# A change to a kernel

A Trainium2 kernel in Tile for eight cores. Each change is traced through the code before it is run; then its result is given, and at the end why.

## The inputs

From the reference program:

~~~python
D_MODEL = 1024
BATCH = 1
SEQ = 512
DEPTH = 2
POOL_WIDTH = 256
POOL_GROUPS = 4
POOL_GROUP_DIM = POOL_WIDTH // POOL_GROUPS
POOL_WINDOWS = (2, 4, 8, 16)
ATTN_HEADS = 4
ATTN_QK_DIM = 64
ATTN_V_DIM = 2 * ATTN_QK_DIM
ATTN_QK_WIDTH = ATTN_HEADS * 2 * ATTN_QK_DIM
ATTN_WIDTH = ATTN_HEADS * ATTN_V_DIM
Q_BLOCK = 128
LRU_WIDTH = 256
LRU_BLOCKS = 4
LRU_BLOCK_DIM = LRU_WIDTH // LRU_BLOCKS
LRU_CONV_WIDTH = 4
LRU_C = 8.0
LRU_DIRECTIONS = 2
N_BRANCH = 3
D_FF = 2816
NORM_EPS = 1e-6
SUBLN_EPS = 1e-5
IN_SPLITS = (POOL_WIDTH, ATTN_QK_WIDTH, ATTN_QK_WIDTH, ATTN_WIDTH, LRU_WIDTH, LRU_WIDTH, N_BRANCH * D_MODEL)
IN_WIDTH = 256 + 512 + 512 + 512 + 256 + 256 + 3 * 1024
kernel_name = "hybrid_pool_diffattn_rglru_encoder"
_first_inputs = setup_float32
_narrow_inputs = setup_float32
~~~

The reference program's inputs, by name, type and shape, before any split over the cores:

~~~text
x: bfloat16 [1, 512, 1024]
ffn1_norm: bfloat16 [2, 1024]
ffn1_w_in: bfloat16 [2, 1024, 5632]
ffn1_w_out: bfloat16 [2, 2816, 1024]
mix_norm: bfloat16 [2, 1024]
w_in: bfloat16 [2, 1024, 5376]
pool_w: bfloat16 [2, 4, 64, 64]
pool_scale: bfloat16 [2, 256]
attn_lambda: bfloat16 [2, 4, 64]
attn_subln: bfloat16 [2, 128]
lru_conv_w: bfloat16 [2, 4, 256]
lru_conv_b: bfloat16 [2, 256]
lru_w_a: bfloat16 [2, 2, 4, 64, 64]
lru_b_a: bfloat16 [2, 2, 256]
lru_w_x: bfloat16 [2, 2, 4, 64, 64]
lru_b_x: bfloat16 [2, 2, 256]
lru_lambda: bfloat16 [2, 2, 256]
w_branch_pool: bfloat16 [2, 256, 1024]
w_branch_attn: bfloat16 [2, 512, 1024]
w_branch_lru: bfloat16 [2, 256, 1024]
merge_bias: bfloat16 [2, 3, 1024]
w_out: bfloat16 [2, 1024, 1024]
ffn2_norm: bfloat16 [2, 1024]
ffn2_w_in: bfloat16 [2, 1024, 5632]
ffn2_w_out: bfloat16 [2, 2816, 1024]
final_norm: bfloat16 [1024]
~~~

## The kernel

This version passes the check below. Parts that the changes do not touch are left out, as marked.

~~~python
import math
import numpy as np
import concourse.bass as bass
from concourse import mybir
AF = mybir.ActivationFunctionType
OP = mybir.AluOpType
AX = mybir.AxisListType
BF = mybir.dt.bfloat16
F32 = mybir.dt.float32
I32 = mybir.dt.int32
GROUPS = [list(range(8))]
ALL8 = ("core_a", "core_b", "hbm")
PAIR4 = ("core_a", "core_b")
D, S, F, L = 1024, 512, 2816, 2
# ... lines 15 to 33 left out
def _consts():
    q = np.arange(S)
    dist = np.abs(q[:, None] - q[None, :]).astype(np.float32)
    bias = np.zeros((8, 128, 2, S), np.float32)
# ... lines 38 to 40 left out
        bias[c] = rows.reshape(2, 128, S).transpose(1, 0, 2)
    band = np.zeros((4, 128, 4, S), np.float32)
# ... lines 43 to 48 left out
        band[g] = m.reshape(4, 128, S).transpose(1, 0, 2)
# ... lines 50 to 62 left out
def kernel(tc, ins, outs):
# ... lines 64 to 87 left out
    ):
        def pst(shape=(128, 512), dt=F32, name="ps"):
            return pp.tile(list(shape), dt, name=name, tag="ps")
        def dma(o, i, eng=None):
            return (eng or nc.sync).dma_start(out=o, in_=i)
        def gated(anchor, fns):
            for k, fn in enumerate(fns):
                r = fn()
                if k == 0 and anchor is not None:
                    tc.add_manual_dep(
                        r.ins, anchor.ins.name,
                        mybir.DependencyInfo(mybir.DependencyClass.Sync, mybir.DependencyReason.DATA),
                        reason="paced load")
        W = {}
        def ffn_loads(key, l):
            wi = fp.tile([128, 8, 2, FC], BF, name=f"wi_{key}{l}", tag="wi")
            wo = fp.tile([128, 3, D], BF, name=f"wo_{key}{l}", tag="wo")
            W[key, l] = (wi, wo)
            src = ins[f"{key}_w_in"][l].rearrange("(t p) f -> p t f", p=128)
            ws = ins[f"{key}_w_out"][l]
            fns = []
            for u in range(2):
                for c in range(2):
                    fns.append(lambda c=c, u=u: dma(wi[:, 4 * c:4 * c + 4, u, :],
                                                    src[:, 4 * c:4 * c + 4, bass.ds(pid * FC + F * u, FC)]))
            fns.append(lambda: dma(wo[:, 0:2, :], ws[0:256, :].rearrange("(t p) d -> p t d", p=128)))
            fns.append(lambda: dma(wo[:96, 2, :], ws[256:352, :]))
            return fns
        def mix_loads(l):
# ... lines 117 to 122 left out
            ba = wp.tile([128, 4, 128], BF, name=f"ba{l}")
            bl = wp.tile([128, 8, 128], BF, name=f"bl{l}")
            wom = wp.tile([128, D], BF, name=f"wom{l}")
# ... lines 126 to 134 left out
            gate = [lambda b=b: dma(wg[:, :, b, :], w[:, :, bass.ds(pid * 128 + 2304 + 1024 * b, 128)])
# ... lines 136 to 143 left out
        for h in range(2):
            dma(xrow[32 * h:32 * h + 32, :], ins["x"][0, bass.ds(pid * 32 + 256 * h, 32), :])
        ident = wp.tile([128, 128], BF, name="ident")
        dma(ident[:], ident_d[:, :], nc.scalar)
        gr = wp.tile([16, 128], BF, name="gr")
        gr2 = wp.tile([40, 128], BF, name="gr2")
        dma(gr[0:16], ins["ffn1_norm"].rearrange("l (t p) -> (l t) p", p=128), nc.scalar)
        ones = wp.tile([128, 128], BF, name="ones")
        nc.vector.memset(ones[:], 1.0 / D)
        pr = wp.tile([32, 128], BF, name="pr")
# ... lines 154 to 172 stand in the diff
        bpr = wp.tile([64, 2, 4, 128], BF, name="bpr")
        for l in range(L):
            dma(pw[:, l], ins["pool_w"][l].rearrange("g c d -> c g d"))
            dma(bpr[:, l], ins["w_branch_pool"][l].rearrange("(g c) d -> c g d", g=4))
        dma(gr2[0:16], ins["mix_norm"].rearrange("l (t p) -> (l t) p", p=128))
        dma(gr2[16:32], ins["ffn2_norm"].rearrange("l (t p) -> (l t) p", p=128))
        dma(gr2[32:40], ins["final_norm"].rearrange("(t p) -> t p", p=128))
        dma(sel[:], sel_d[bass.ds(par, 1)].rearrange("o c d -> (o c) d"))
        fold = wp.tile([64, 32], BF, name="fold")
        dma(fold[:], fold_d[:, :])
# ... lines 183 to 185 left out
        bias = wp.tile([128, 2, S], mybir.dt.float16, name="bias")
        band = wp.tile([128, 4, S], BF, name="band")
# ... lines 188 to 191 left out
        def newton_rsqrt(v, n, tag, iters=2):
            y = ap.tile([128, n], F32, name=f"ny{tag}", tag=f"ny{tag}")
            t = ap.tile([128, n], F32, name=f"nt{tag}", tag=f"nt{tag}")
            nc.vector.tensor_scalar(y[:].bitcast(I32), v.bitcast(I32), -0.5, float(0x5F3759DF),
                                    op0=OP.mult, op1=OP.add)
            yield
            for _ in range(iters):
                nc.vector.tensor_tensor(t[:], y[:], y[:], op=OP.mult)
                yield
                nc.vector.scalar_tensor_tensor(t[:], t[:], -0.5, v, op0=OP.mult, op1=OP.mult)
                yield
                nc.vector.scalar_tensor_tensor(y[:], t[:], 1.5, y[:], op0=OP.add, op1=OP.mult)
                yield
            return y
# ... lines 206 to 208 left out
        last = {}
# ... lines 210 to 212 left out
        def sum_sq(sq):
            ss = sp.tile([128, 64], F32, name="ss", tag="ss")
# ... lines 215 to 218 left out
        def gtiles(h):
            return ([bp.tile([128, 8, 128], BF, name=f"ag{h}{k}", tag=f"ag{h}{k}") for k in range(2)],
                    bp.tile([128, 8, 32], F32, name=f"rs{h}", tag=f"rs{h}"))
        def outs_of(gt):
            return [gt[0][0][:], gt[0][1][:], gt[1][:]]
        def send_x(cc, s, gt, k, xg):
            inc = cc.remote_dma_broadcast_einops(gt[0][k][:], xg[:].rearrange("p t i -> p (t i)"),
                                                 remote_sem=cc.sems[s + k], repeat="R p f -> S p R f")
            cc.wait_inc(cc.sems[s + k], inc, acquire=[gt[0][k][:]])
        def send_r(cc, s, gt, y):
            inc = cc.remote_dma_broadcast_einops(gt[1][:], y, remote_sem=cc.sems[s + 2],
                                                 repeat="R p f -> S p R f")
            cc.wait_inc(cc.sems[s + 2], inc, acquire=[gt[1][:]])
# ... lines 232 to 237 left out
        def exchange(dst, src, stream, **kw):
            with tc.collective(replica_groups=GROUPS, shared_outs=[dst], sems=1, stream=stream) as cc:
                (recv,) = cc.sems
                inc = cc.remote_dma_broadcast_einops(dst, src, remote_sem=recv, **kw)
                cc.wait_inc(recv, inc, acquire=[dst])
        def rtiles(h):
            return [bp.tile([128, 8, 128], BF, name=f"rv{h}{k}", tag=f"rv{h}{k}") for k in range(2)]
        def block(outs_, stream):
            return tc.collective(replica_groups=GROUPS, shared_outs=outs_, sems=len(outs_), stream=stream)
        def send_p(cc, s, r, sa, k):
            inc = cc.remote_dma_broadcast_einops(r[k][:], sa[k][:].rearrange("p s t i -> p s (t i)"),
                                                 remote_sem=cc.sems[s + k], rearrange="R p S f -> S p R f")
            cc.wait_inc(cc.sems[s + k], inc, acquire=[r[k][:]])
        def srcs(h):
            return [bp.tile([128, 8, 4, 32], BF, name=f"sr{h}{k}", tag=f"sr{h}{k}") for k in range(2)]
        def evac(sa, ps, dp, scale):
            o = sa[dp // 2][:, :, 2 * (dp % 2):2 * (dp % 2) + 2, :].rearrange("p s j i -> p j s i")
            i = ps[:].rearrange("p (j s i) -> p j s i", j=2, i=32)
            if dp % 2 == 0:
                r = nc.scalar.activation(o, i, AF.Copy, scale=scale)
# ... lines 258 to 264 stand in the diff
                gt = gtiles(h)
                ctx = block(outs_of(gt), f"s{h}")
                cc = ctx.__enter__()
            xn = ap.tile([128, 8, 32], F32, name=f"x{h}", tag=f"x{h}")
            res["x"] = xn
# ... lines 270 to 288 stand in the diff
                    xg = bp.tile([128, 4, 32], BF, name=f"xg{h}{k}", tag=f"xg{h}{k}")
# ... lines 290 to 302 stand in the diff
                res["xn"] = xo
            else:
                send_r(cc, s, gt, y[:])
                res["g"] = G(gt)
# ... lines 307 to 312 stand in the diff
                    return
        def weave(p, q):
            live = [p, q]
            while live:
                for z in list(live):
                    try:
                        next(z)
                    except StopIteration:
                        live.remove(z)
        def ffn(h, g, key, l, res):
            wi, wo = W[key, l]
            hT = ap.tile([128, 3, 256], BF, name=f"hT{h}", tag=f"hT{h}")
            def mm(ps, u, o, n):
                for t in range(8):
                    last["mm"] = nc.tensor.matmul(ps[:n, :256], lhsT=wi[:, t, u, o:o + n], rhs=g[t],
                                                  start=(t == 0), stop=(t == 7))
            def act(ft, n, pg, pu):
                gt = ap.tile([128, 256], F32, name="gt", tag="gt")
# ... lines 331 to 350 left out
            next(a1)
            p2 = pst(), pst()
            mm(p2[0], 0, 256, 96)
            yield
            run(a1)
            mm(p2[1], 1, 256, 96)
            yield
            run(act(2, 96, *p2))
# ... lines 359 to 368 stand in the diff
                for dp in range(4):
                    for j in range(2):
                        dt = 2 * dp + j
                        nc.tensor.matmul(po[dp][:, 256 * j:256 * j + 256],
                                         lhsT=wo[:96, 2, 128 * dt:128 * dt + 128], rhs=hT[:96, 2],
                                         start=False, stop=True, skip_group_check=True)
                    evac(sa, po[dp], dp, 0.5)
                    if dp % 2:
                        send_p(cc, 0, r, sa, dp // 2)
            res["r"] = r
# ... lines 379 to 381 left out
        def prep():
            pt = pst((128, 32), BF, "pt")
            nc.tensor.transpose(pt[:], pr[:], ident[:32, :32])
            pv = wp.tile([128, 32], F32, name="pv")
# ... lines 386 to 390 left out
            nc.vector.tensor_scalar(t[0][:], lam, -1.0, None, op0=OP.mult)
            lpr = mp.tile([128, 4, 64], F32, name="lpr")
            sm = mp.tile([128, 4], F32, name="lsm")
            for k in range(4):
                nc.vector.tensor_tensor(lpr[:, k], al[:, k // 2, 2 * (k % 2)], al[:, k // 2, 2 * (k % 2) + 1],
                                        op=OP.mult)
            nc.vector.tensor_tensor(t[1][:], t[0][:], lam, op=OP.min)
            nc.vector.tensor_reduce(sm[:], lpr[:], axis=AX.X, op=OP.add)
            nc.scalar.activation(t[2][:], t[1][:], AF.Exp)
            ex = mp.tile([128, 4], F32, name="lex")
# ... lines 401 to 406 stand in the diff
                for g in range(4):
                    nc.tensor.transpose(pt2[:, g], pw[:, l, g], ident[:64, :64])
                pq = mp.tile([64, 8, 96], BF, name=f"pwT{l}")
                nc.gpsimd.memset(pq[:, :, 32:64], 0.0)
                v = pt2[:].rearrange("p g (c i) -> p (g c) i", c=2)
                nc.vector.tensor_copy(pq[:, :, 0:32], v)
                nc.vector.tensor_copy(pq[:, :, 64:96], v)
                pwT.append(pq)
            pc = pst()
            nc.tensor.matmul(pc[:, 0:2], lhsT=sel[:], rhs=pvb[0:64, :], start=True, stop=True)
            dg = wp.tile([64, 8, 128], BF, name="dg")
            bps = [mp.tile([64, 4, 128], BF, name=f"bps{l}") for l in range(L)]
            for l in range(L):
                for j in range(4 * l, 4 * l + 4):
# ... lines 421 to 430 stand in the diff
            for l in range(L):
                nc.vector.tensor_scalar(sub[:, l:l + 1], pv[:, l:l + 1], 1.0 - LAM0[l], None, op0=OP.mult)
            nlam = wp.tile([128, 2], F32, name="nlam")
            for l in range(L):
                nc.vector.tensor_tensor(nlam[:, l:l + 1], ex[:, 2 * l + 1:2 * l + 2], ex[:, 2 * l:2 * l + 1],
                                        op=OP.subtract)
            for l in range(L):
                nc.vector.tensor_scalar(nlam[:, l:l + 1], nlam[:, l:l + 1], -LAM0[l], None, op0=OP.add)
            nc.vector.tensor_scalar(t[5][:], t[3][:], -1.0, None, op0=OP.add)
# ... lines 440 to 448 left out
            sc = wp.tile([64, 2, 2], F32, name="spc")
# ... lines 450 to 455 left out
            for l in range(L):
# ... lines 457 to 464 left out
                P[l] = dict(nlam=nlam[:, l:l + 1], sp=[sc[:, i, l:l + 1] for i in range(2)],
# ... lines 466 to 469 left out
            yield
        def mixer(l, g0, x, r1, res, pace):
            w, p = W["mix", l], P[l]
            g = [g0, None]
            LX = mp.tile([64, 515], BF, name="LX")
# ... lines 475 to 480 stand in the diff
            PT = mp.tile([32, S], BF, name="PT")
            VP = mp.tile([128, 4, 160], BF, name="VP")
            TG = mp.tile([128, 3, S], F32, name="TG")
            XF = mp.tile([128, S], BF, name="XF")
            tr = mp.tile([64, S], F32, name="tr")
            ti = mp.tile([64, S], F32, name="ti")
            aa = mp.tile([64, S], F32, name="aa")
            th = mp.tile([64, S], F32, name="lth")
            hs = mp.tile([64, S], BF, name="hs")
            BL = mp.tile([128, 256], BF, name="BL")
            def add1_mul(eng, o, i0, i1):
                if eng is nc.vector:
                    eng.scalar_tensor_tensor(o, i0, 1.0, i1, op0=OP.add, op1=OP.mult)
                else:
                    eng.tensor_scalar(o, i0, 1.0, None, op0=OP.add)
                    eng.tensor_tensor(o, o, i1, op=OP.mult)
            def proj(h, wt):
                ps = pst()
                for t in range(8):
                    last["mm"] = nc.tensor.matmul(ps[:, :256], lhsT=w[wt][:, t, :], rhs=g[h][t],
                                                  start=(t == 0), stop=(t == 7))
                return ps
            def mulr(h, o, ps, a=0, b=128, sc=None):
                if sc is None:
                    nc.vector.tensor_tensor(o, ps[a:b, :256], g[h].rs[a:b], op=OP.mult)
# ... lines 506 to 512 stand in the diff
            def vt_evac(h, ps):
                vt = ap.tile([128, 256], BF, name="vt", tag="vt")
                mulr(h, vt[:], ps)
                return vt
            def vp_build(h, vt):
                pv = pst((128, 2, 160), BF, "pvt")
                for st in range(2):
                    nc.tensor.transpose(pv[:, st, 0:128], vt[:, 128 * st:128 * st + 128], ident[:])
                    nc.tensor.transpose(pv[:, st, 128:160], PT[:, 256 * h + 128 * st:256 * h + 128 * st + 128],
                                        ident[:32, :32])
                nc.vector.tensor_copy(VP[:, 2 * h:2 * h + 2], pv[:])
            def gate(h, b, ps=None, o=0):
                ps = ps or pst()
                for t in range(8):
                    nc.tensor.matmul(ps[:, o:o + 256], lhsT=w["wg"][:, t, b, :], rhs=g[h][t],
                                     start=(t == 0), stop=(t == 7))
                return ps
            def gate_mul(h, b, ps, o=0):
                nc.vector.tensor_tensor(TG[:, b, 256 * h:256 * h + 256], ps[:, o:o + 256], g[h].rs, op=OP.mult)
            def gate_act(h, b):
# ... lines 533 to 546 stand in the diff
                ps = pst()
                for j in range(4):
                    nc.tensor.matmul(ps[:, :c1 - c0], lhsT=p["dg"][:, j], rhs=LX[:, c0 + j:c1 + j],
                                     start=(j == 0), stop=(j == 3))
                nc.scalar.activation(XF[:, c0:c1], ps[:, :c1 - c0], AF.Identity, bias=p["cb"])
            def lru_gate(k):
                c0, c1 = COL[k]
                ps = pst()
# ... lines 555 to 561 left out
            def lru_i(k, eng):
                c0, c1 = COL[k]
                add1_mul(eng, ti[:, c0:c1], ti[:, c0:c1], XF[0:64, c0:c1])
            def lru_y(k, eng):
                c0, c1 = COL[k]
                eng.tensor_tensor(tr[:, c0:c1], aa[:, c0:c1], aa[:, c0:c1], op=OP.mult)
                add1_mul(eng, tr[:, c0:c1], tr[:, c0:c1], th[:, c0:c1])
            def lru_sq(k):
                c0, c1 = COL[k]
                nc.scalar.activation(th[:, c0:c1], tr[:, c0:c1], AF.Sqrt, scale=0.25)
            def lru_u(k, eng):
                c0, c1 = COL[k]
                eng.tensor_tensor(ti[:, c0:c1], ti[:, c0:c1], th[:, c0:c1], op=OP.mult)
            def scan_f(k):
                c0, c1 = COL[k]
                nc.vector.tensor_tensor_scan(hs[0:32, c0:c1], aa[0:32, c0:c1], ti[0:32, c0:c1],
                                             0.0 if k == 0 else hs[0:32, c0 - 1:c0], op0=OP.mult, op1=OP.add)
            pres = {}
            po1 = post(1, r1, x[1], ("mx", l), pres)
            pl = proj(0, "wl")
# ... lines 582 to 617 stand in the diff
            QT = mp.tile([128, 256], BF, name="QT")
            nc.vector.tensor_copy(QT[:], QF[:, bass.ds(vpar, 256)])
            conv(1)
            Ex, dgs, pss = {}, {}, {}
            def score(qt):
                for m in range(2):
                    ps = pst()
                    nc.tensor.matmul(ps[:], lhsT=QT[64 * m:64 * m + 64, 128 * qt:128 * qt + 128],
                                     rhs=KT[64 * m:64 * m + 64, :], start=True, stop=True)
                    pss[qt, m] = ps
            score(0)
            lru_gate(1)
# ... lines 630 to 641 stand in the diff
                Ex[qt, m] = e, su
            def diag(qt, m):
                e, su = Ex[qt, m]
                rc = mp.tile([128, 1], F32, name=f"rc{qt}{m}")
                nc.vector.reciprocal(rc[:], su[:])
                if m == 1:
                    nc.vector.tensor_tensor(rc[:], rc[:], p["nlam"], op=OP.mult)
                d = mp.tile([128, 128], BF, name=f"dgm{qt}{m}")
                nc.vector.tensor_scalar(d[:], ident[:], rc[:], None, op0=OP.mult)
# ... lines 651 to 677 stand in the diff
                    for m in range(2):
                        nc.tensor.matmul(ps[:, 128 * kt:128 * kt + 128],
                                         lhsT=Ex[qt, m][0][:, 128 * kt:128 * kt + 128], rhs=dgs[qt, m][:],
                                         start=(m == 0), stop=(m == 1))
                wt = ap.tile([128, S], BF, name="wt", tag="wt")
# ... lines 683 to 686 left out
            pa = None
            drs = []
            def att_v(qt, wt):
                po = pst()
                for kt in range(4):
                    nc.tensor.matmul(po[:, :128], lhsT=wt[:, 128 * kt:128 * kt + 128], rhs=VP[:, kt, 0:128],
                                     start=(kt == 0), stop=(kt == 3))
                jk = ap.tile([128, 128], BF, name="jk", tag="jk")
                nc.scalar.activation(jk[:], po[:, :128], AF.Square, accum_out=vs[:, qt:qt + 1])
                nc.scalar.activation(vs[:, qt:qt + 1], vs[:, qt:qt + 1], AF.Sqrt, bias=epst[:], scale=1.0 / 128)
                return po
            def att_n(qt, po):
                nc.vector.tensor_copy(oa[:, qt], po[:, :128])
                y = ap.tile([128, 1], F32, name="ry", tag="ry")
                nc.vector.reciprocal(y[:], vs[:, qt:qt + 1])
# ... lines 702 to 737 stand in the diff
            bctx.__exit__(None, None, None)
            pace(2)
# ... lines 740 to 755 stand in the diff
                    nc.tensor.matmul(ys[h][0][:, :256], lhsT=p["wpl"][a:a + 32, R], rhs=bla[a:a + 32, R, :],
# ... lines 757 to 792 stand in the diff
            for _ in f:
                pass
        x, g = [None, None], [None, None]
        gts = [gtiles(h) for h in range(2)]
        with block([o for gt in gts for o in outs_of(gt)], "b") as cc:
            pgt = pst((128, 16), BF, "pgt")
            nc.tensor.transpose(pgt[:], gr[0:16], ident[:16, :16])
            nc.vector.tensor_copy(gains[:, 0:16], pgt[:])
            pxt = pst((128, 8, 64), BF, "pxt")
            for t in range(8):
                nc.tensor.transpose(pxt[:, t, :], xrow[:, 128 * t:128 * t + 128], ident[:64, :64])
            sq = bp.tile([128, 8, 64], BF, name="sqi")
            nc.scalar.activation(sq[:], pxt[:], AF.Square)
            for h in range(2):
                for k in range(2):
                    a, b = 4 * k, 4 * k + 4
                    xg = bp.tile([128, 4, 32], BF, name=f"xg{h}{k}", tag=f"xg{h}{k}")
                    last["xg"] = nc.vector.tensor_tensor(xg[:], pxt[:, a:b, 32 * h:32 * h + 32],
                                                         gain_bc(("f1", 0), a, b), op=OP.mult)
# ... lines 812 to 817 stand in the diff
            try:
                while True:
                    next(ng)
            except StopIteration as e:
                y = e.value
            for h in range(2):
                send_r(cc, 3 * h, gts[h], y[:, 32 * h:32 * h + 32])
# ... lines 825 to 827 left out
        def unit(h, g, key, l, pend=None, hooks=()):
            res = {}
# ... lines 830 to 847 left out
            if pend:
                until(pend, "R")
            run(f)
            return res["r"]
        mix = {0: mix_loads(0)}
        pp_ = prep()
        next(pp_)
        for l in range(L):
            last_l = l + 1 == L
# ... lines 857 to 863 stand in the diff
                x[1], g[1] = pres["x"], pres["g"]
                gated(last["evac"], mix[1][1])
            q0 = {}
            r1 = unit(1, g[1], "ffn1", l, post(0, r0, x[0], ("mx", l), q0))
            x[0], g[0] = q0["x"], q0["g"]
            def pace(k, l=l):
                if k == 0:
                    if l == 0:
                        gated(last["mm"], mix[0][1][2:] + const_loads[:1])
                    else:
# ... lines 874 to 882 stand in the diff
            q0, q1 = {}, {}
            gts = [gtiles(h) for h in range(2)]
            with block([o for gt in gts for o in outs_of(gt)], "b") as cc:
                a, b = (post(h, mres["r"][h], x[h], ("f2", l), q, cc, 3 * h, gts[h])
# ... lines 887 to 893 stand in the diff
                loads = ffn_loads("ffn1", 1)
                gated(last["xg"], loads[:3])
                mix[1] = mix_loads(1)
            r0 = unit(0, g[0], "ffn2", l)
            if not last_l:
                gated(last["evac"], loads[3:])
            q0, q1 = {}, {}
            nk = ("fin", 0) if last_l else ("f1", l + 1)
            r1 = unit(1, g[1], "ffn2", l, post(0, r0, x[0], nk, q0))
            x[0], g[0] = q0["x"], q0.get("g")
# ... lines 904 to 910 stand in the diff
                for t in range(2):
                    nc.tensor.transpose(po[32 * q:32 * q + 32, t, :], xn[:, 2 * q + t, :], ident[:],
                                        tile_position=(0, 32 * q))
            ob = mp.tile([128, 256], BF, name=f"ob{h}")
            nc.vector.tensor_copy(ob[:], po[:].rearrange("p t i -> p (t i)"))
            og = mp.tile([128, 8, 256], BF, name=f"og{h}", tag=("bla", "ata")[h])
            exchange(og[:], ob[:], f"s{h}", repeat="R p f -> S p R f")
# ... lines 918 to 924 left out
~~~

## The check

Each version is built for the chip and then run in the instruction-level simulator with its race detector on. The run must end, and the outputs must be finite and agree with the reference within bounds. A version can fail by a data race, a semaphore race, a deadlock, NaN or inf, wrong values, a read of memory that it has not written, or a refusal by the build. The simulator fills memory that was never written with NaN and refuses most reads of bytes that still belong to an earlier tile. Tile gives a tile its slot at its first write; tiles of one tag take their slots in the order in which the code first writes them, while other ready work may be reordered; a deadlock over slots is found when the kernel is built.

## Change 1, to the kernel above

~~~diff
--- before.py
+++ after.py
@@ -154,19 +154,21 @@
         nc.vector.memset(pr[:], 0.0)
         epst = wp.tile([128, 1], F32, name="epst")
         nc.vector.memset(epst[:], 1e-5)
+        epsn = wp.tile([128, 1], F32, name="epsn")
+        nc.vector.memset(epsn[:], 1e-6)
+        dmy = wp.tile([128, 1], F32, name="dmy")
         dma(pr[14:16, 0:64], ins["lru_lambda"].rearrange("l a b -> l (a b)"), nc.scalar)
         al = wp.tile([128, 2, 4, 64], BF, name="al")
         dma(al[:], ins["attn_lambda"][:, :, :].unsqueeze(0).to_broadcast([128, 2, 4, 64]), nc.scalar)
         dma(pr[0:2], ins["attn_subln"][:, :], nc.scalar)
         dma(pr[2:10, 0:64], ins["lru_conv_w"].rearrange("l j c -> (l j) c"), nc.scalar)
         dma(pr[10:12, 0:64], ins["lru_conv_b"][:, :], nc.scalar)
+        dma(pr[12:14, 0:64], ins["lru_b_a"].rearrange("l a b -> l (a b)"), nc.scalar)
+        dma(pr[12:14, 64:128], ins["lru_b_x"].rearrange("l a b -> l (a b)"), nc.scalar)
         fw = ffn_loads("ffn1", 0)
-        gated(None, fw[:2])
-        dma(pr[12:14, 0:64], ins["lru_b_a"].rearrange("l a b -> l (a b)"))
-        dma(pr[12:14, 64:128], ins["lru_b_x"].rearrange("l a b -> l (a b)"))
+        gated(None, fw[:4])
         dma(pr[16:24, 0:64], ins["pool_scale"].rearrange("l (g c) -> (l g) c", g=4))
         dma(pr[24:30], ins["merge_bias"].rearrange("l b d -> (l b) d"))
-        gated(None, fw[2:4])
         sel = wp.tile([64, 128], BF, name="sel")
         pw = wp.tile([64, 2, 4, 64], BF, name="pw")
         lw = wp.tile([128, 2, 4, 32], BF, name="lw")
@@ -258,7 +260,7 @@
             else:
                 r = nc.vector.tensor_scalar(o, i, scale, None, op0=OP.mult)
             last["evac"] = r
-        def post(h, r, x, gkey, res, cc=None, s=0, gt=None):
+        def post(h, r, x, gkey, res, cc=None, s=0, gt=None, quick=False):
             fin = gkey[0] == "fin"
             ctx = None
             if not fin and cc is None:
@@ -270,19 +272,19 @@
             sq = bp.tile([128, 8, 32], BF, name=f"sq{h}", tag=f"sq{h}")
             if fin:
                 xf32 = bp.tile([128, 8, 32], F32, name=f"xf{h}", tag=f"xf{h}")
-            for k in range(2):
+            s1 = [bp.tile([128, 4, 128], BF, name=f"s1{h}{k}", tag=f"s1{h}{k}") for k in range(2)]
+            s2 = [bp.tile([128, 2, 128], BF, name=f"s2{h}{k}", tag=f"s2{h}{k}") for k in range(2)]
+            xa = [bp.tile([128, 128], F32, name=f"xa{h}{k}", tag=f"xa{h}{k}") for k in range(2)]
+            def piece(k):
                 a, b = 4 * k, 4 * k + 4
-                s1 = bp.tile([128, 4, 128], BF, name=f"s1{h}", tag=f"s1{h}")
-                nc.vector.tensor_tensor(s1[:], r[k][:, 0:4], r[k][:, 4:8], op=OP.add)
-                yield None
-                s2 = bp.tile([128, 2, 128], BF, name=f"s2{h}", tag=f"s2{h}")
-                nc.vector.tensor_tensor(s2[:], s1[:, 0:2], s1[:, 2:4], op=OP.add)
-                yield None
-                xa = bp.tile([128, 128], F32, name=f"xa{h}", tag=f"xa{h}")
-                nc.vector.tensor_tensor(xa[:], s2[:, 0], x[:, a:b].rearrange("p t i -> p (t i)"), op=OP.add)
-                yield None
-                nc.vector.tensor_tensor(xn[:, a:b].rearrange("p t i -> p (t i)"), s2[:, 1], xa[:], op=OP.add)
-                yield None
+                nc.vector.tensor_tensor(s1[k][:], r[k][:, 0:4], r[k][:, 4:8], op=OP.add)
+                yield
+                nc.vector.tensor_tensor(s2[k][:], s1[k][:, 0:2], s1[k][:, 2:4], op=OP.add)
+                yield
+                nc.vector.tensor_tensor(xa[k][:], s2[k][:, 0], x[:, a:b].rearrange("p t i -> p (t i)"), op=OP.add)
+                yield
+                nc.vector.tensor_tensor(xn[:, a:b].rearrange("p t i -> p (t i)"), s2[k][:, 1], xa[k][:], op=OP.add)
+                yield
                 if fin:
                     nc.vector.tensor_tensor(xf32[:, a:b], xn[:, a:b], gain_bc(gkey, a, b), op=OP.mult)
                 else:
@@ -290,13 +292,33 @@
                     last["xg"] = nc.vector.tensor_tensor(xg[:], xn[:, a:b], gain_bc(gkey, a, b), op=OP.mult)
                     send_x(cc, s, gt, k, xg)
                 nc.scalar.activation(sq[:, a:b], xn[:, a:b], AF.Square)
-                yield "AB"[k]
+                yield
+            pa, pb = piece(0), piece(1)
+            next(pa)
+            yield None
+            next(pa)
+            yield None
+            for _ in range(3):
+                next(pb)
+                yield None
+                next(pa)
+                yield "A" if _ == 0 else None
+            next(pb)
+            yield None
+            next(pb)
+            yield "B"
             ss = sum_sq(sq)
             yield "S"
-            v = ap.tile([128, 32], F32, name=f"v{h}", tag=f"v{h}")
-            nc.vector.tensor_scalar(v[:], ss[:, 0:32], 1e-6, None, op0=OP.add)
-            yield None
-            y = yield from newton_rsqrt(v[:], 32, f"n{h}")
+            if quick:
+                y = ap.tile([128, 32], F32, name=f"v{h}", tag=f"v{h}")
+                nc.scalar.activation(y[:], ss[:, 0:32], AF.Sqrt, bias=epsn[:])
+                yield None
+                nc.vector.reciprocal(y[:], y[:])
+            else:
+                v = ap.tile([128, 32], F32, name=f"v{h}", tag=f"v{h}")
+                nc.vector.tensor_scalar(v[:], ss[:, 0:32], 1e-6, None, op0=OP.add)
+                yield None
+                y = yield from newton_rsqrt(v[:], 32, f"n{h}")
             if fin:
                 xo = bp.tile([128, 8, 32], BF, name=f"xo{h}", tag=f"xo{h}")
                 nc.vector.tensor_tensor(xo[:], xf32[:], y[:].unsqueeze(1).broadcast_to([128, 8, 32]), op=OP.mult)
@@ -307,6 +329,16 @@
             if ctx:
                 ctx.__exit__(None, None, None)
             yield "R"
+        def steps(*fns):
+            for f in fns:
+                f()
+                yield
+        def table(fn):
+            nc.scalar.activation(dmy[:], epst[:], fn)
+        def warm(n):
+            ps = pst()
+            for _ in range(n):
+                nc.tensor.matmul(ps[:, :128], lhsT=ones[:], rhs=ones[:], start=True, stop=True)
         def until(gen, label):
             for v in gen:
                 if v == label:
@@ -359,10 +391,10 @@
             r, sa = rtiles(h), srcs(h)
             with block([t[:] for t in r], f"s{h}") as cc:
                 po = [pst() for _ in range(4)]
-                for dp in range(4):
-                    for j in range(2):
-                        dt = 2 * dp + j
-                        for ft in range(2):
+                for ft in range(2):
+                    for dp in range(4):
+                        for j in range(2):
+                            dt = 2 * dp + j
                             nc.tensor.matmul(po[dp][:, 256 * j:256 * j + 256],
                                              lhsT=wo[:, ft, 128 * dt:128 * dt + 128], rhs=hT[:, ft],
                                              start=(ft == 0 and j == 0), stop=False, skip_group_check=True)
@@ -401,6 +433,7 @@
             nc.scalar.activation(ex[:], sm[:], AF.Exp)
             nc.vector.tensor_scalar(t[3][:], t[2][:], 1.0, None, op0=OP.add)
             nc.scalar.activation(t[4][:], t[3][:], AF.Ln)
+            yield
             pwT = []
             for l in range(L):
                 pt2 = pst((64, 4, 64), BF, "pt2")
@@ -421,10 +454,9 @@
                     nc.gpsimd.tensor_scalar(dg[:, j], sel[:], pv[0:64, 2 + j:3 + j], None, op0=OP.mult)
                 for g in range(4):
                     c = 16 + 4 * l + g
-                    nc.gpsimd.tensor_scalar(bps[l][:, g], bpr[:, l, g], pv[0:64, c:c + 1], None, op0=OP.mult)
+                    nc.vector.tensor_scalar(bps[l][:, g], bpr[:, l, g], pv[0:64, c:c + 1], None, op0=OP.mult)
             cb = wp.tile([128, 2], F32, name="cb")
             nc.vector.tensor_copy(cb[:], pc[:, 0:2])
-            yield
             hb = wp.tile([128, 32], F32, name="hb")
             nc.vector.tensor_scalar(hb[:], pv[:], 0.5, None, op0=OP.mult)
             sub = wp.tile([128, 2], F32, name="sub")
@@ -475,6 +507,8 @@
             nc.gpsimd.memset(LX[:, 0:2], 0.0)
             nc.gpsimd.memset(LX[:, 514:515], 0.0)
             GL = mp.tile([128, 256], F32, name="GL")
+            if l == 0:
+                nc.gpsimd.memset(GL[:], 0.0)
             GG = mp.tile([128, 256], F32, name="GG")
             KT = mp.tile([128, S], BF, name="KT")
             QF = mp.tile([128, S], BF, name="QF")
@@ -506,7 +540,8 @@
                 else:
                     nc.vector.scalar_tensor_tensor(o, ps[a:b, :256], sc, g[h].rs[a:b], op0=OP.mult, op1=OP.mult)
             def lx_evac(h, ps):
-                mulr(h, LX[:, 2 + 256 * h:258 + 256 * h], ps, 0, 64)
+                last["lx"] = nc.vector.tensor_tensor(LX[:, 2 + 256 * h:258 + 256 * h], ps[0:64, :256],
+                                                     g[h].rs[0:64], op=OP.mult)
             def lp_evac(h, ps):
                 mulr(h, GL[64 * h + 32:64 * h + 64, :], ps, 64, 96)
                 mulr(h, PT[:, 256 * h:256 * h + 256], ps, 96, 128)
@@ -533,14 +568,12 @@
                 v = TG[:, b, 256 * h:256 * h + 256]
                 nc.scalar.activation(v, v, AF.Tanh, bias=p["mb"][b], scale=0.5)
             U = mp.tile([128, 256], F32, name="gu")
-            def gelu_a(h):
-                a, b = 64 * h + 32, 64 * h + 64
-                nc.scalar.activation(U[a:b], GL[a:b], AF.Square, scale=math.sqrt(0.044715))
-                add1_mul(nc.gpsimd, U[a:b], U[a:b], GL[a:b])
-            def gelu_b(h):
-                a, b = 64 * h + 32, 64 * h + 64
-                nc.scalar.activation(U[a:b], U[a:b], AF.Tanh, scale=math.sqrt(2.0 / math.pi))
-                add1_mul(nc.gpsimd, GG[a:b], U[a:b], GL[a:b])
+            def gelu_a():
+                nc.scalar.activation(U[:], GL[:], AF.Square, scale=math.sqrt(0.044715))
+                add1_mul(nc.gpsimd, U[:], U[:], GL[:])
+            def gelu_b():
+                nc.scalar.activation(U[:], U[:], AF.Tanh, scale=math.sqrt(2.0 / math.pi))
+                add1_mul(nc.gpsimd, GG[:], U[:], GL[:])
             COL = [(0, 255), (255, 512)]
             def conv(k):
                 c0, c1 = COL[k]
@@ -582,36 +615,43 @@
             pace(0)
             lx_evac(0, pl)
             pk = proj(0, "wk")
-            lp_evac(0, pl)
-            mulr(0, KT[:, 0:256], pk)
             pq = proj(0, "wq")
             conv(0)
             until(po1, "A")
-            mulr(0, QF[:, 0:256], pq, sc=0.125)
+            mulr(0, KT[:, 0:256], pk)
             lru_gate(0)
             pv_ = proj(0, "wv")
             until(po1, "B")
+            table(AF.Exp)
             lru_a(0)
+            until(po1, "S")
             g00 = gate(0, 0)
-            until(po1, "S")
-            vt = vt_evac(0, pv_)
-            lru_y(0, nc.vector)
-            lru_sq(0)
-            until(po1, "R")
+            keep = {}
+            table(AF.Sqrt)
+            def vt0():
+                keep["vt"] = vt_evac(0, pv_)
+            weave(po1, steps(
+                lambda: mulr(0, QF[:, 0:256], pq, sc=0.125),
+                lambda: mulr(0, PT[:, 0:256], pl, 96, 128),
+                vt0,
+                lambda: lru_y(0, nc.vector),
+                lambda: lru_sq(0),
+                lambda: table(AF.Exp),
+                lambda: vp_build(0, keep["vt"])))
             lru_i(0, nc.gpsimd)
             lru_u(0, nc.gpsimd)
+            mulr(0, GL[32:64, :], pl, 64, 96)
             res["x1"] = pres["x"]
             g[1] = pres["g"]
-            vp_build(0, vt)
             gate_mul(0, 0, g00)
             bla = mp.tile([128, 8, 256], BF, name="bla", tag="bla")
             ata = mp.tile([128, 8, 256], BF, name="ata", tag="ata")
             bctx = block([bla[:], ata[:]], "b")
             cc = bctx.__enter__()
             pl = proj(1, "wl")
-            pace(1)
             pk = proj(1, "wk")
             lx_evac(1, pl)
+            pace(1)
             pq = proj(1, "wq")
             mulr(1, KT[:, 256:512], pk)
             mulr(1, QF[:, 256:512], pq, sc=0.125)
@@ -630,12 +670,10 @@
             score(1)
             lru_a(1)
             pv_ = proj(1, "wv")
-            lp_evac(1, pl)
             def soft(qt, m):
-                sc = ap.tile([128, S], F32, name="sc", tag="sc")
+                sc = pss[qt, m]
                 mn = ap.tile([128, 1], F32, name="mn", tag="mn")
-                nc.vector.tensor_tensor_reduce(sc[:], pss[qt, m][:], bias[:, qt], -1.0, 1e30, OP.add, OP.min,
-                                               mn[:])
+                nc.vector.tensor_tensor_reduce(sc[:], sc[:], bias[:, qt], -1.0, 1e30, OP.add, OP.min, mn[:])
                 e = mp.tile([128, S], BF, name=f"e{qt}{m}")
                 su = mp.tile([128, 1], F32, name=f"su{qt}{m}")
                 nc.scalar.activation(e[:], sc[:], AF.Exp, bias=mn[:], scale=-1.0, accum_out=su[:])
@@ -651,27 +689,20 @@
                 dgs[qt, m] = d
             soft(0, 0)
             soft(0, 1)
+            lp_evac(1, pl)
+            gelu_a()
             soft(1, 0)
             soft(1, 1)
-            gelu_a(0)
-            gelu_a(1)
-            gelu_b(0)
-            gelu_b(1)
+            lru_y(1, nc.vector)
+            gelu_b()
+            table(AF.Sqrt)
+            lru_sq(1)
+            diag(0, 0)
+            diag(0, 1)
+            lru_i(1, nc.vector)
             vt = vt_evac(1, pv_)
             g01 = gate(0, 1)
             gate(0, 2, g01, 256)
-            vp_build(1, vt)
-            diag(0, 0)
-            diag(0, 1)
-            lru_i(1, nc.gpsimd)
-            lru_y(1, nc.vector)
-            lru_sq(1)
-            pq = pst()
-            for h in range(2):
-                sts = (0, 1, 2) if h == 0 else (1, 2, 3)
-                for i, st in enumerate(sts):
-                    nc.tensor.matmul(pq[64 * h:64 * h + 32, :256], lhsT=VP[:, st, 128:160],
-                                     rhs=band[:, st, 256 * h:256 * h + 256], start=(i == 0), stop=(i == 2))
             def att_t(qt):
                 ps = pst()
                 for kt in range(4):
@@ -702,36 +733,44 @@
                 dr = ap.tile([128, 128], BF, name="dr", tag="dr")
                 nc.vector.tensor_scalar(dr[:], ident[:], y[:], None, op0=OP.mult)
                 drs.append(dr)
-            scan_f(0)
             wt0 = att_t(0)
+            vp_build(1, vt)
             diag(1, 0)
             diag(1, 1)
+            scan_f(0)
             lru_u(1, nc.vector)
             nc.vector.tensor_tensor_scan(hs[32:64, ::-1], aa[32:64, ::-1], ti[32:64, ::-1], 0.0,
                                          op0=OP.mult, op1=OP.add)
-            scan_f(1)
             wt1 = att_t(1)
             po0 = att_v(0, wt0)
+            pq = pst()
+            for h in range(2):
+                sts = (0, 1, 2) if h == 0 else (1, 2, 3)
+                for i, st in enumerate(sts):
+                    nc.tensor.matmul(pq[64 * h:64 * h + 32, :256], lhsT=VP[:, st, 128:160],
+                                     rhs=band[:, st, 256 * h:256 * h + 256], start=(i == 0), stop=(i == 2))
+            scan_f(1)
+            po1_ = att_v(1, wt1)
             att_n(0, po0)
-            g10 = gate(1, 0)
-            po1_ = att_v(1, wt1)
             att_n(1, po1_)
+            table(AF.Silu)
             plr = pst()
             for h in range(2):
                 nc.tensor.matmul(plr[64 * h + 32:64 * h + 64, :256], lhsT=fold[:],
                                  rhs=hs[:, 256 * h:256 * h + 256], start=True, stop=True)
-            for h in range(2):
-                nc.vector.tensor_copy(BL[64 * h:64 * h + 32, :], pq[64 * h:64 * h + 32, :256])
-            for h in range(2):
-                a, b = 64 * h + 32, 64 * h + 64
-                nc.vector.tensor_tensor(BL[a:b, :], plr[a:b, :256], GG[a:b, :], op=OP.mult)
             AT = mp.tile([128, 256], BF, name="AT")
             pa = pst()
             for qt in range(2):
                 nc.tensor.matmul(pa[:, 128 * qt:128 * qt + 128], lhsT=oa[:, qt], rhs=drs[qt][:],
                                  start=True, stop=True)
             nc.scalar.activation(AT[:], pa[:, :256], AF.Copy, scale=p["sub"])
-            for k, (dst, sr) in enumerate(((bla, BL), (ata, AT))):
+            for h in range(2):
+                nc.vector.tensor_copy(BL[64 * h:64 * h + 32, :], pq[64 * h:64 * h + 32, :256])
+            for h in range(2):
+                a, b = 64 * h + 32, 64 * h + 64
+                nc.vector.tensor_tensor(BL[a:b, :], plr[a:b, :256], GG[a:b, :], op=OP.mult)
+            g10 = gate(1, 0)
+            for k, (dst, sr) in ((1, (ata, AT)), (0, (bla, BL))):
                 inc = cc.remote_dma_broadcast_einops(dst[:], sr[:], remote_sem=cc.sems[k],
                                                      repeat="R p f -> S p R f")
                 cc.wait_inc(cc.sems[k], inc, acquire=[dst[:]])
@@ -740,16 +779,22 @@
             rr, sas = [rtiles(h) for h in range(2)], [srcs(h) for h in range(2)]
             actx = block([t[:] for r in rr for t in r], "c")
             cc = actx.__enter__()
+            gate_act(0, 0)
+            gate_mul(0, 1, g01)
+            gate_act(0, 1)
+            gate_mul(0, 2, g01, 256)
+            gate_act(0, 2)
             gate(1, 1, g10, 256)
             g12 = gate(1, 2)
-            gate_mul(0, 1, g01)
-            gate_mul(0, 2, g01, 256)
             gate_mul(1, 0, g10)
+            gate_act(1, 0)
             gate_mul(1, 1, g10, 256)
-            gate_mul(1, 2, g12)
-            for h, b in ((0, 0), (0, 2), (0, 1), (1, 0), (1, 2), (1, 1)):
-                gate_act(h, b)
+            gate_act(1, 1)
             ys = [(pst(), pst()) for _ in range(2)]
+            for h in range(2):
+                for j in range(4):
+                    nc.tensor.matmul(ys[h][0][:, 256:512], lhsT=w["ba"][:, j], rhs=ata[:, 2 * j + h, :],
+                                     start=(j == 0), stop=(j == 3))
             for R in range(8):
                 for h in range(2):
                     a = 64 * h
@@ -757,36 +802,42 @@
                                      start=(R == 0), stop=(R == 7))
                     nc.tensor.matmul(ys[h][1][:, :256], lhsT=w["bl"][a + 32:a + 64, R],
                                      rhs=bla[a + 32:a + 64, R, :], start=(R == 0), stop=(R == 7))
-            for h in range(2):
-                for j in range(4):
-                    nc.tensor.matmul(ys[h][0][:, 256:512], lhsT=w["ba"][:, j], rhs=ata[:, 2 * j + h, :],
-                                     start=(j == 0), stop=(j == 3))
             mgs = [ap.tile([128, 3, 256], BF, name="mg", tag="mg") for _ in range(2)]
-            def merge_pl(h):
-                mg = mgs[h]
-                for b, yy in ((0, ys[h][0]), (2, ys[h][1])):
-                    nc.vector.scalar_tensor_tensor(mg[:, b], TG[:, b, 256 * h:256 * h + 256], 1.0, yy[:, :256],
-                                                   op0=OP.add, op1=OP.mult)
-                nc.vector.tensor_tensor(mg[:, 0], mg[:, 0], mg[:, 2], op=OP.add)
             def merge_a(h):
-                mg = mgs[h]
-                nc.vector.scalar_tensor_tensor(mg[:, 1], TG[:, 1, 256 * h:256 * h + 256], 1.0,
+                nc.vector.scalar_tensor_tensor(mgs[h][:, 0], TG[:, 1, 256 * h:256 * h + 256], 1.0,
                                                ys[h][0][:, 256:512], op0=OP.add, op1=OP.mult)
-                nc.vector.tensor_tensor(mg[:, 0], mg[:, 0], mg[:, 1], op=OP.add)
-            merge_pl(0)
+            def merge_p(h, b=0, k=0):
+                nc.vector.scalar_tensor_tensor(mgs[h][:, 1 + k], TG[:, b, 256 * h:256 * h + 256], 1.0,
+                                               ys[h][k][:, :256], op0=OP.add, op1=OP.mult)
+                nc.vector.tensor_tensor(mgs[h][:, 0], mgs[h][:, 0], mgs[h][:, 1 + k], op=OP.add)
+            def merge_l(h):
+                merge_p(h, 2, 1)
+            def wom(h, dp):
+                ps = pst()
+                for j in range(2):
+                    dt = 2 * dp + j
+                    nc.tensor.matmul(ps[:, 256 * j:256 * j + 256], lhsT=w["wom"][:, 128 * dt:128 * dt + 128],
+                                     rhs=mgs[h][:, 0], start=True, stop=True)
+                return ps
+            def put(h, dp, ps):
+                evac(sas[h], ps, dp, 0.5)
+                if dp % 2:
+                    send_p(cc, 2 * h, rr[h], sas[h], dp // 2)
             merge_a(0)
-            merge_pl(1)
+            merge_p(0)
+            merge_l(0)
             merge_a(1)
-            for h in range(2):
-                for dp in range(4):
-                    ps = pst()
-                    for j in range(2):
-                        dt = 2 * dp + j
-                        nc.tensor.matmul(ps[:, 256 * j:256 * j + 256], lhsT=w["wom"][:, 128 * dt:128 * dt + 128],
-                                         rhs=mgs[h][:, 0], start=True, stop=True)
-                    evac(sas[h], ps, dp, 0.5)
-                    if dp % 2:
-                        send_p(cc, 2 * h, rr[h], sas[h], dp // 2)
+            q0 = [wom(0, dp) for dp in range(3)]
+            gate_mul(1, 2, g12)
+            gate_act(1, 2)
+            put(0, 0, q0[0])
+            put(0, 1, q0[1])
+            merge_p(1)
+            put(0, 2, q0[2])
+            put(0, 3, wom(0, 3))
+            merge_l(1)
+            for dp in range(4):
+                put(1, dp, wom(1, dp))
             actx.__exit__(None, None, None)
             res["r"] = rr
         def run(f):
@@ -812,6 +863,7 @@
                     send_x(cc, 3 * h, gts[h], k, xg)
             gated(last["xg"], fw[4:])
             ss = sum_sq(sq)
+            warm(32)
             v = ap.tile([128, 64], F32, name="vi")
             nc.vector.tensor_scalar(v[:], ss[:], 1e-6, None, op0=OP.add)
             ng = newton_rsqrt(v[:], 64, "ni")
@@ -857,7 +909,8 @@
             if l == 0:
                 r0 = unit(0, g[0], "ffn1", 0, None,
                           [lambda: gated(last["mm"], mix[0][0] + const_loads[1:]),
-                           lambda: next(pp_), lambda: next(pp_)])
+                           lambda: next(pp_)])
+                next(pp_)
                 gated(last["evac"], mix[0][1][:2])
             else:
                 r0 = unit(0, g[0], "ffn1", l, pend)
@@ -874,9 +927,9 @@
                         gated(last["mm"], mix[1][2])
                 if k == 1:
                     if l == 0:
-                        gated(last["mm"], mix[0][2] + ffn_loads("ffn2", 0))
+                        gated(last["lx"], mix[0][2] + ffn_loads("ffn2", 0))
                     else:
-                        gated(last["mm"], ffn_loads("ffn2", 1))
+                        gated(last["lx"], ffn_loads("ffn2", 1))
             mres = {}
             mixer(l, g[0], x, r1, mres, pace)
             x[1] = mres["x1"]
@@ -887,7 +940,9 @@
                         for h, q in ((0, q0), (1, q1)))
                 until(a, "A")
                 until(a, "B")
+                warm(10)
                 until(a, "S")
+                warm(10)
                 weave(a, b)
             x, g = [q0["x"], q1["x"]], [q0["g"], q1["g"]]
             if not last_l:
@@ -904,7 +959,9 @@
             if not last_l:
                 gated(last["evac"], mix[1][0])
             pres = q1
-            pend = post(1, r1, x[1], nk, q1)
+            pend = post(1, r1, x[1], nk, q1, quick=last_l)
+            if last_l:
+                table(AF.Sqrt)
         def finish(h, xn):
             po = pst((128, 2, 128), BF, "po")
             for q in range(4):
~~~

### Trace

1. The hunks in order.
 - Constants: new `epsn`, `dmy` [128,1] F32. The `pr[12:14]` loads move to the scalar queue, and `fw[:4]` issues at once.
 - `post`: pieces A and B interleave as generators. `s1`, `s2`, `xa` get a tag per k, and a `quick` Sqrt plus reciprocal path appears.
 - New helpers `steps`, `table` (writes `dmy`) and `warm` (one "ps" tile, n matmuls).
 - `ffn`: `ft` becomes the outer loop over `po[0..3]`.
 - `prep`: a yield moves, and `bps` goes to VectorE.
 - `mixer` start: `GL` memset under `if l == 0`. `lx_evac` records `last["lx"]`, and `gelu_a`/`gelu_b` cover 128 partitions.
 - `mixer` first half: evacuations of `pl`, `pk`, `pq` are reordered, with a `weave` of `po1` and `steps`.
 - `soft`: `sc` becomes the PSUM tile `pss[qt, m]`. Softmax, LRU and pool order changes.
 - Mixer tail: `ata` is sent before `bla`; gates, `ys` groups, merges and `wom` are reordered.
 - Outer code: `warm(32)`, `warm(10)` twice, one hook fewer with a `next(pp_)` after, `last["lx"]` as anchor, `quick=last_l`, `table(AF.Sqrt)`.

2. `post`. `piece` yields five times: after `s1`, `s2`, `xa`, `xn`, and `sq`. The driver calls `next(pa)` twice (`s1`, `s2`). The loop's three trips do pb `s1`/pa `xa`, pb `s2`/pa `xn`, pb `xa`/pa `xg`+send+`sq`. Two further `next(pb)` calls do `xn`, then `xg`+send+`sq`. Each piece therefore gets all five sections, and `sum_sq(sq)` follows both halves. Does label "A" now come too soon? It is yielded after only `xa` of A, but the label only steers where tracing pauses, and Tile tracks the data. The sends stay k=0 then k=1, on `cc.sems[s + k]`. Order and counts hold.

3. `quick`. `y = Sqrt(ss + 1e-6)`, then `reciprocal(y)`. `epsn` is memset to 1e-6 before use. `ones` holds 1/D, so the value intended is the same as the Newton path's. The tile is [128,32], the shape that the `unsqueeze(1)` product wants. ScalarE may read `ss` in either memory.

4. `table` and `warm`. `dmy` is only written, always by ScalarE, from the written `epst`. `warm` uses the written `ones` as both operands, with `start=True` in a bank that nobody else owns. Its slot frees after the last matmul, and nothing it needs comes from a later tile.

5. `ffn`. For each `po[dp]` the order is now ft0/j0 (start), ft0/j1, then ft1/j0, ft1/j1, then the 96-row part. By the Trainium skill's PSUM page, the start clears the bits of the bank, j1 finds its bits clear and overwrites, and ft1 adds. The start is still the first matmul in each bank, so the sums are right. All four `po` tiles were already live together before the old second loop.

6. `prep`. One yield moves up, and the total of three `next(pp_)` calls is unchanged: one at creation, one hook, one after `unit`. `P` is complete before `mixer`. `bps` on VectorE takes a BF input and a [64,1] F32 scalar, which is legal.

7. `gelu` over the whole tile. `gelu_a` now runs `nc.scalar.activation(U[:], GL[:], AF.Square, ...)`, then `add1_mul(nc.gpsimd, U[:], U[:], GL[:])`. `gelu_b` reads `GL[:]` again. Who writes the 128 rows of `GL`? `mulr(0, GL[32:64, :], pl, 64, 96)` fills rows 32–63. `lp_evac(1, pl)` fills `GL[64 * h + 32:64 * h + 64, :]`, rows 96–127. Rows 0–31 and 64–95 come only from `nc.gpsimd.memset(GL[:], 0.0)`, guarded by `if l == 0`.
 - Trip l = 0: the memset covers all rows before the two evacuations, and every read is of written bytes.
 - Trip l = 1: `GL = mp.tile([128, 256], F32, name="GL")` runs again, because it stands inside `mixer(l, ...)`. It is a new tile that gets its slot at its first write, the `mulr` on rows 32–63. The memset is skipped, so rows 0–31 and 64–95 have no write under this tile.
 - Does the zero of layer 0 carry over? If `GL` has one slot, those rows hold bytes that belong to the layer 0 tile, and the simulator refuses their read. If it has two, the rows were never written by either `GL`. Both readings end the same way.
 The former `gelu_a(h)` touched only `U[a:b]` and `GL[a:b]`, rows 32–63 and 96–127, so the removed form never reached the gap. `LX` in the same function has its edge memsets in every layer. The read of unwritten rows at l = 1 is certain on any schedule.

8. First half of `mixer`. The lambdas use `pq`, `pl`, `pv_` before those names are rebound, since `weave` drains both generators. `PT[:, 0:256]` is written in step two of `steps`, and `vp_build(0, ...)` reads it in step seven. `weave` also runs `po1` past "R", which is its last statement. `pres["g"]` is then set.

9. `soft` in place. `tensor_tensor_reduce` reads one PSUM input (`sc`) and one SBUF input (`bias`), writes F32 to PSUM, and Exp then reads the bank. The Trainium skill allows one PSUM tensor input on VectorE and 4-byte writes. Tile orders the two engines on the bank.
 Slots: `pl`, four `pss` and `pv_` are live, six tiles apart from temporaries. If one is short, the later tile waits for a `soft`, which needs no later PSUM tile. No cycle forms.

10. Mixer tail. `ata` uses `cc.sems[1]` and `bla` uses `cc.sems[0]`, each with its own wait, the same as before except for order. In `ys[h][0]` the `ba` group completes in columns 256–511 before the R = 0 start clears bits. Cleared bits keep data, and nothing more is added there. Merges: `merge_a` writes `mgs[h][:, 0]`, `merge_p` adds gate 0, and `merge_l` adds gate 2 from `ys[h][1]`. `gate_act(1, 2)` precedes `merge_l(1)`. At the three early `wom` tiles, `g12`, two `ys[1]` banks and three `wom` make six, and `gate_mul(1, 2, g12)` depends on no `wom`. Nothing faulty is found.

11. `last["lx"]` is set by `lx_evac(1, pl)` before `pace(1)` in both layers. The anchor is a VectorE instruction that does not wait for the paced loads. No cycle.

12. Weighing. The only fault found is step 7, and it does not depend on timing: in the second layer `gelu_a` reads rows 0–31 and 64–95 of a `GL` tile that only layer 0 ever cleared. The values in `U` and `GG` on those rows are unused later (`GG[a:b, :]` with a = 32, 96), so wrong outputs would not result; the refusal of the read comes first. The forecast is a refused read of stale or unwritten bytes. The remaining doubt is whether the carried-over zeros are accepted for a same-tag slot.

Verdict before the run: it reads memory that it has not written, or goes out of bounds (chance of passing: 12 in 100).

### Result

The version read memory that it had not written, or went out of bounds.

~~~text
concourse.bass_interp.WorkerFailure: Worker process crashed during simulation: 1 (exit code 1), 2 (exit code 1), 3 (exit code 1), 4 (exit code 1), 5 (exit code 1), 6 (exit code 1), 7 (exit code 1), 8 (exit code 1)
Worker 1 raised RuntimeError: Attempt to read data for sbuf tensor GL_2020 (id: 346) accessed memory that's potentially conflicting with
- GL_709 (line 509, id: 120)
(The other workers' errors are in this exception's `raised`, and on stderr.)
~~~

## Trying a fix

Step 7 of the trace found this fault. The refused tensor GL_2020 is the second layer's `GL`, read whole by `gelu_a`; GL_709 is the first layer's, whose bytes still fill rows 0–31 and 64–95, since `if l == 0:` keeps the memset from the second tile.

~~~diff
--- before.py
+++ after.py
@@ -508,6 +508,5 @@
             nc.gpsimd.memset(LX[:, 514:515], 0.0)
             GL = mp.tile([128, 256], F32, name="GL")
-            if l == 0:
-                nc.gpsimd.memset(GL[:], 0.0)
+            nc.gpsimd.memset(GL[:], 0.0)
             GG = mp.tile([128, 256], F32, name="GG")
             KT = mp.tile([128, S], BF, name="KT")
~~~

With the memset in both layers, each `GL` tile has all 128 rows written before `gelu_a` reads them, and both `mulr` writes to `GL` stand after it in the code. `U` and `GG` are then written whole before their reads. The new memset waits for the last reader of the layer 0 tile, which depends on nothing of layer 1, so no cycle arises. A fault later in layer 1, such as in the `quick` path, may still be hidden. Chance of passing: 88 in 100.

The patched version passed the check.

The run confirms that the guard was the fault, and the check found no second one behind it, the `quick` path included; the patched version was not run on a chip. The patch cures the read, since layer 1's `GL` is now written whole. It gives up only the guard, at the price of one more Pool memset. Narrowing `gelu_a` and `gelu_b` back to row slices would also do, but would take back their widening.

## Why change 1 failed

The deciding rule is that most reads of bytes which still belong to an earlier tile are refused, whatever they hold, and the read of `GL[:]` by `gelu_a` is one of them; it comes from the stated check. Before the change `gelu_a(h)` and `gelu_b(h)` read only rows `a:b`, which the evacuations had written.

By the code only the checker objects: the old bytes are layer 0's zeros, and of `GG` only `GG[a:b, :]` is used later. No run on a chip shows it.

The trace in hindsight. The forecast was right, by the real cause, and step 7 decided it. The recounts agree: five yields per piece, seven `steps` entries, six tiles in step 9 and six in step 10. The message settles step 7's fork, one slot or two, as shared bytes, and step 12's doubt whether carried-over zeros are accepted: they are not. Step 6 takes the yields of `prep` in part from left-out lines, and steps 9 and 10 close on slots without the pool's size being printed. The trace named no second fault, and the patched version, which keeps everything but the guard, showed none.

To carry over. When an instruction is widened from row slices to a whole tile inside a function called once per layer, check that each call's new tile has every row written; a `memset` under `if l == 0` fills only the first call's tile.
